# A change to a kernel

A Trainium2 kernel in Tile. Each change is traced through the code before it is run; then its result is given, and at the end why.

## The inputs

From the reference program:

~~~python
D_MODEL = 1024
BATCH = 1
SEQ = 256
DEPTH = 1
ATT_HEADS = 8
ATT_HEAD_DIM = 64
ATT_KV_GROUPS = 2
ATT_HPG = ATT_HEADS // ATT_KV_GROUPS
ATT_WIDTH = ATT_HEADS * ATT_HEAD_DIM
KV_WIDTH = ATT_KV_GROUPS * ATT_HEAD_DIM
N_BRANCH = 3
L_CMP = 32
STRIDE_CMP = 16
CMP_HIDDEN = 256
L_SEL = 64
N_SELECT = 16
N_FORCED_LOCAL = 2
FORCE_BONUS = 1000.0
WINDOW = 512
Q_BLOCK = 128
ROPE_THETA = 500000.0
ROPE_DIM = ATT_HEAD_DIM // 4
HG_HEADS = 4
HG_DK = 128
HG_DV = 128
HG_WIDTH = HG_HEADS * HG_DV
HG_CHUNK = 64
MIX_WIDTH = ATT_WIDTH + HG_WIDTH
IN_SIZES = (ATT_WIDTH, KV_WIDTH, KV_WIDTH, KV_WIDTH, KV_WIDTH, KV_WIDTH, KV_WIDTH,
            ATT_HEADS * N_BRANCH, HG_HEADS * HG_DK, HG_HEADS * HG_DK, HG_WIDTH, HG_WIDTH)
IN_WIDTH = sum(IN_SIZES)
N_EXPERTS = 32
TOP_K = 4
D_FF = 1024
SWIGLU_LIMIT = 7.0
SWIGLU_ALPHA = 1.702
MOE_BLOCK = 256
DN_ALPHA = (2 * DEPTH) ** 0.25
DN_BETA = (8 * DEPTH) ** -0.25
LN_EPS = 1e-5
RMS_EPS = 1e-6
F32 = jnp.float32
~~~

The reference program's inputs, by name, type and shape:

~~~text
x: float32 [1, 256, 1024]
positions: int32 [1, 256]
w_in: float32 [1, 1024, 3352]
pe_cmp: float32 [1, 32, 64]
w_ck1: float32 [1, 2048, 256]
w_ck2: float32 [1, 256, 64]
w_cv1: float32 [1, 2048, 256]
w_cv2: float32 [1, 256, 64]
hg_lb: float32 [2, 512]
hg_norm_g: float32 [1, 128]
w_o: float32 [1, 1024, 1024]
ln1_g: float32 [1, 1024]
ln1_b: float32 [1, 1024]
w_router: float32 [1, 1024, 32]
b_router: float32 [1, 32]
w_gate_up: float32 [1, 32, 1024, 2048]
b_gate_up: float32 [1, 32, 2048]
w_down: float32 [1, 32, 1024, 1024]
b_down: float32 [1, 32, 1024]
ln2_g: float32 [1, 1024]
ln2_b: float32 [1, 1024]
~~~

## The kernel

This version passes the check below. Parts that the changes do not touch are left out, as marked.

~~~python
from contextlib import ExitStack
import numpy as np
import concourse.bass as bass
import concourse.tile as tile
from concourse import mybir
from concourse._compat import with_exitstack
F32 = mybir.dt.float32
F32R = mybir.dt.float32r
BF16 = mybir.dt.bfloat16
I32 = mybir.dt.int32
U8 = mybir.dt.uint8
U32 = mybir.dt.uint32
AF = mybir.ActivationFunctionType
OP = mybir.AluOpType
AX = mybir.AxisListType
PSUM = bass.MemoryType.PSUM
P = 128
D = 1024
S = 256
KD = D // P
NEXP = 32
CAP = 64
FF = 1024
ALPHA = float(np.float32(2.0 ** 0.25))
LN_EPS = 1e-5
RMS_EPS = 1e-6
GELU = float(2.0 * np.sqrt(2.0 / np.pi))
SET_LN_EXP = 'natural_log_exp_and_others'
NPAGES = 26
LAX = 1
SCRATCH = 1024
NR = 4
AT_ALID = 8
AT_FALL = 16
AT_LN2 = 24
WARM = 30
GATE = {'wq0': 2.75, 'wq1': 5.75, 'wkg0': 8.75, 'wkg1': 11.5, 'wgh0': 14.5, 'wgh1': 17.5, 'wqa0': 20.25, 'wqa1': 23.25, 'wvs0': 26.25, 'wkv0': 29.0, 'wc00': 32.0, 'wc10': 35.0, 'wc01': 37.75, 'wc11': 40.75, 'wi0': 43.75, 'wi1': 46.5, 'wo2': 49.5, 'wo3': 61.75, 'wo0': 64.5, 'wo1': 69.75, 'bias': 86.0, 'xres': 87.5, 'ln1': 90.25, 'g0_0': 91.0, 'g0_1': 94.0, 'g0_2': 101.75, 'g0_3': 104.5, 'g0_4': 107.5, 'g0_5': 110.5, 'g0_6': 113.25, 'g0_7': 118.0, 'g1_0': 122.0, 'g1_1': 124.75, 'g1_2': 127.75, 'g1_3': 130.75, 'g1_4': 137.5, 'g1_5': 140.25, 'g1_6': 143.25, 'g1_7': 151.0, 'd0_0': 153.75, 'd0_1': 156.75, 'd0_2': 159.75, 'd0_3': 167.25}
RES = 4
MIX_AT = ('pcT', 'vh')
PRIO = {'splits': 1, 'proj': 50, 'out': 60, 'gates': 10, 'silu': 10, 'levels': 10, 'keys': 8, 'queries': 48, 'comp': 9, 'heads': 4, 'states': 11, 'tables': 3, 'biases': 30, 'sums': 29, 'norm': 3, 'g0': 49, 'g1': 3}
T_TAB = 12.0
POOL_BIAS = -0.5
NHI = 4
NWO = 1
HALVES = 0
UNIT = 2
KZ_AT = 'ps4'
WC_AT = 6
PARTS = ((4,), (5,), (6, 7))
ROUTER_AT = 'rec'
LAST = [(4, 512), (4, 512), (8, 256), (8, 256)]
LAST_ORDER = (("p", 0), ("a", 0), ("p", 1), ("p", 2), ("a", 1), ("a", 2))
SPLIT_2 = (768, 704)
ORDER = ('f', 'q', 'kg', 'gh', 'qa', 'vs', 'kvc', 'i')
C_ID, C_I4, C_SLOT, C_EXP, C_END = 0, 128, 160, 224, 256
B_INV, B_UPP, B_CMP, B_NEG, B_BLK, B_MSK, B_LB, B_PE, B_C2, B_WR, B_NG, B_BR, B_G1, B_B1, B_END = PK = (
    0, 8, 136, 168, 296, 304, 306, 314, 330, 586, 842, 970, 1002, 1010, 1018)
PK_NEXT = dict(zip(PK[:-1], PK[1:]))
TWO_PI = 6.283185307179586
PI_1 = 6.28125
PI_2 = float(np.float32(np.floor((TWO_PI - PI_1) * 2 ** 21) / 2 ** 21))
PI_3 = float(np.float32(TWO_PI - PI_1 - PI_2))
MAGIC = 1.5 * 2 ** 23
POLL = "poll"
class Clock:
    def __init__(self):
        self.at = {e: 0.0 for e in ("PE", "ACT", "DVE", "POOL", "SP", "DMA")}
        self.mem = {}
        self.same = {}
        self.end = 0.0
        self.tables = None
    def rect(self, ap):
        if getattr(ap.tensor, "_space", None) is None:
            return None
        size = mybir.dt.size(ap.dtype)
        pitch, rows = ap.ap[0]
        p0, lo = divmod(ap.offset, pitch) if pitch else (0, ap.offset)
        hi = lo + sum(abs(st) * (n - 1) for st, n in ap.ap[1:]) + 1
        return self.same.get(ap.tensor.name, ap.tensor.name), p0, p0 + rows, lo * size, hi * size
    def ready(self, ap):
        return self.look(ap, False)
    def look(self, ap, write, eng=None):
        r = self.rect(ap)
        t = 0.0
        if r:
            for q0, q1, lo, hi, w, rd, e in self.mem.get(r[0], ()):
                if q0 < r[2] and r[1] < q1 and lo < r[4] and r[3] < hi and (e != eng or not write and eng != "PE"):
                    t = max(t, w, rd if write else 0.0)
        return t
    def note(self, ap, w, rd, eng):
        r = self.rect(ap)
        if r:
            m = self.mem.setdefault(r[0], [])
            if w:
                m[:] = [x for x in m if not (r[1] <= x[0] and x[1] <= r[2] and r[3] <= x[2] and x[3] <= r[4])]
            m.append((*r[1:], w, rd, eng))
            del m[:-48]
    def dma(self, outs, ins):
        x = outs[0]
        t = max([self.at["SP"]] + [self.look(o, True) for o in outs])
        self.at["SP"] = t + .5
        self.at["DMA"] = max(self.at["DMA"], t + 1.5) + int(np.prod(x.shape)) * mybir.dt.size(x.dtype) / 360e3
        self.note(x, self.at["DMA"] + .9, 0.0, "DMA")
    def run(self, eng, cost, outs, ins, late=.12):
        t = self.at[eng]
        for x in ins:
            t = max(t, self.look(x, False, eng))
        for x in outs:
            t = max(t, self.look(x, True, eng))
        end = t + cost
        self.at[eng] = end
        for x in ins:
            self.note(x, 0.0, end + late, eng)
        for x in outs:
            self.note(x, end + late, 0.0, eng)
        self.end = max(self.end, end + late)
class Timed:
    def __init__(self, eng, name, clock):
        self.eng, self.name, self.clock = eng, name, clock
    def __getattr__(self, op):
        f = getattr(self.eng, op)
        def call(*args, **kw):
            r = f(*args, **kw)
            aps = [x for x in list(args) + [v for k, v in kw.items() if k != "accum_out"] if isinstance(x, bass.AP)]
            outs = aps[:1] + [kw[k] for k in ("accum_out",) if k in kw]
            size = lambda x: int(np.prod([n for _, n in x.ap[1:]]))
            if op == "dma_start":
                self.clock.dma(outs, aps[1:])
# ... lines 129 to 136 left out
            if self.name == "PE":
# ... lines 138 to 140 left out
                elif aps[2].dtype == F32:
                    cost = max(.43 if n < 96 else 0, .00167 * n)
                    if aps[1].ap[1][1] <= 64 and len(aps[1].ap) == 2:
                        cost /= 128 // aps[1].ap[1][1]
                else:
                    cost = max(n, 256) * .00042 if aps[2].dtype == F32R else n * .00042
            elif self.name == "ACT":
                cost = .1 + .00083 * n + (.1 if "accum_out" in kw else 0)
                fn = args[2] if op == "activation" else None
                for names, st in (((AF.Sigmoid,), "s"), ((AF.Sin,), "t"), ((AF.Exp, AF.Ln, AF.Square), "e")):
                    if fn in names and st != self.clock.tables:
                        cost += 1.28
                        self.clock.tables = st
            elif self.name == "DVE":
                two = len(aps) > 2 or op in ("tensor_tensor_scan", "scalar_tensor_tensor", "tensor_reduce", "copy_predicated")
# ... lines 156 to 162 left out
class Merge:
    def __init__(self, clock):
        self.clock = clock
        self.fired = {}
        self.streams = []
        self.now = 0.0
    def add(self, gen, prio):
        self.streams.append([prio, len(self.streams), gen, 0.0, None])
    def fire(self, name, after=0.0):
        self.fired[name] = max(self.clock.end, self.now) + after
    def run(self):
        live, idle = list(self.streams), 0
        self.streams = []
        while live:
            t = self.clock.at["PE"]
            key = lambda s: (max(s[3], t, self.fired[s[4]] if s[4] else 0.0), s[0], s[1])
            best = min((s for s in live if s[4] is None or s[4] in self.fired), key=key)
            self.now = key(best)[0]
            self.clock.end = 0.0
            try:
                r = next(best[2])
# ... lines 184 to 189 left out
                else:
                    best[3] = self.clock.end if r is None else r
            except StopIteration:
                live.remove(best)
            idle = idle + 1 if self.clock.end == 0.0 else 0
            assert idle < 5000, ([s[4] for s in live], self.now)
            live += self.streams
            self.streams = []
class Pages:
    def __init__(self, pool, n, clock):
        self.pool, self.clock = pool, clock
        self.tiles, self.kind = [None] * (n // 2), [None] * (n // 2)
        self.whole = list(range(n))
        self.part = {1024: [], 512: []}
        for pair in range(n // 2):
            self.renew(pair, "G")
    def renew(self, pair, kind):
        if self.kind[pair] != kind:
            self.kind[pair] = kind
            self.tiles[pair] = self.pool.tile([P, 4096], F32, name=f"page{pair}", tag=f"page{pair}")
            self.clock.same[self.tiles[pair].tensor.name] = f"page{pair}"
    def usable(self, kind="G"):
        return [pg for pg in self.whole if self.kind[pg // 2] == kind or pg ^ 1 in self.whole]
    def pairs(self):
        return [pg for pg in self.whole if pg ^ 1 in self.whole and self.whole.index(pg ^ 1) < self.whole.index(pg)]
    def halves(self):
        return 2 * len(self.usable()) + len(self.part[1024])
    def fits(self, n, whole=False):
        return bool(self.usable() or not whole and (len(self.part[1024]) >= max(1, n // 1024) or n == 512 and self.part[512]))
    def get(self, n, kind="G", last=False, near=None, apart=False):
        if n == 4096:
            two = self.pairs()
# ... lines 222 to 228 left out
        if n == 2048:
# ... lines 230 to 233 left out
            double = [pg for pg in ok if pg ^ 1 in self.whole]
            first = (double or single) if apart else (single or double)
            pg = near if near in ok else first[-1 if last else 0]
            self.whole.remove(pg)
            self.renew(pg // 2, kind)
            return (pg, 0, n)
        if not self.part[n]:
            up = self.get(2 * n, last=True)
            if up is None:
                return None
# ... lines 244 to 261 left out
    def ap(self, key):
        pg, o, n = key
        o += pg % 2 * 2048
        return self.tiles[pg // 2][:, o:o + n]
def shaped(ap, shape):
    n = int(np.prod(shape))
    names = "abcde"[:len(shape)]
    v = ap[:, :n]
    if len(shape) == 1:
        return v
    return v.rearrange(f"p ({' '.join(names)}) -> p {' '.join(names)}", **{c: s for c, s in zip(names[:-1], shape[:-1])})
@with_exitstack
def layer(ctx: ExitStack, tc: tile.TileContext, a: dict, out: bass.AP, dbg=None, n_exp=NEXP, cap_limit=CAP):
# ... lines 275 to 278 left out
    def dump(name, t):
        if dbg and name in dbg:
            sp.dma_start(dbg[name], t)
    const = ctx.enter_context(tc.tile_pool(name="const", bufs=1))
    page_pool = ctx.enter_context(tc.tile_pool(name="pages", bufs=1))
    psum = ctx.enter_context(tc.tile_pool(name="psum", bufs=1, space=PSUM))
    ctx.enter_context(tc.manual_schedule())
    pages = Pages(page_pool, NPAGES, clock)
    banks = [psum.tile([P, 512], F32, name=f"bank{i}") for i in range(8)]
# ... lines 288 to 290 left out
    def grab(n):
        free_banks.sort()
        if len(free_banks) < n or free_banks[n - 1][0] > mg.now + .2:
            return None
        ids = [free_banks.pop(0)[1] for _ in range(n)]
        bk = [banks[i] for i in ids]
        for i, b_ in zip(ids, bk):
            held[id(b_)] = i
        return bk
    def take(n):
        mg.now += 1e6
        return grab(n)
    def drop(*bk):
        for b_ in bk:
            free_banks.append((clock.look(b_, True), held.pop(id(b_))) if mg.now < 1e6 else (mg.now, held.pop(id(b_))))
    class Buf:
        def __init__(self, words, kind="G", key=None):
            self.key = key if key is not None else pages.get(words, kind)
            assert self.key is not None, "no page"
            self.ap = pages.ap(self.key)
        def v(self, *shape, dt=F32):
            ap = self.ap if dt == F32 else self.ap.bitcast(dt)
            return shaped(ap, shape) if shape else ap
        def free(self):
            pages.put(self.key)
            self.key = None
            pump()
    buf = lambda words, kind="G": Buf(words, kind)
    waiting = []
    def need(words, kind="G"):
        key = pages.get(words, kind)
        while key is None:
            waiting.append(words)
            yield POLL
            waiting.remove(words)
            key = pages.get(words, kind)
        return Buf(words, key=key)
    queue, loaded, mates = [], {}, {}
    fine = {f"d{n_exp - 1}_3": ((0, 4), (4, 6), (6, 8)), "wf1": ((0, 2), (2, 4))}
    def want(name, src, shape, kind="pre"):
        queue.append((name, src, shape, kind))
    held_back, aside = [], []
    def issuer():
        return aside.pop() if aside else sp
    def pump():
        while queue and not held_back:
            name, src, shape, kind = queue[0]
            if name == "pk":
                queue.pop(0)
# ... lines 340 to 342 left out
                continue
            whole = kind == "pre" or kind == "small" and shape[2] == 2048
            if waiting or mg.now < GATE.get(name, 0.0) or not pages.fits(shape[2] if kind == "small" else 2048, whole):
                return
            if "att1" not in mg.fired and kind != "small" and pages.halves() - 2 < (RES if GATE else (4, 10)[kind == "exp"]):
                return
            queue.pop(0)
            if kind == "small":
                rows, cols, words_ = shape
                bf = Buf(words_)
                loaded[name] = ([bf], bf.ap[:rows, words_ - cols:])
                sp.dma_start(loaded[name][1], src)
                continue
            if kind == "pre":
                bf = Buf(2048)
                loaded[name] = ([bf], bf.v(*shape))
                for t in range(2):
                    sp.dma_start(loaded[name][1][:, t], src[:, t])
                continue
            n = shape[0] // 2
            bufs = None
            if kind == "exp" and name[0] in "gd" and mates.get(name):
                other = mates[name][0]
                if int(name[-1]) % 2 == 0 and mg.now >= 1e6:
                    key = pages.get(4096)
                    if key is None and int(name[1:-2]) > LAX:
                        queue.insert(0, (name, src, shape, kind))
                        return
                    if key is not None:
                        queue.pop(0)
                        two = [Buf(0, key=(key[0] + i, 0, 2048)) for i in range(2)]
                        issuer().dma_start(pages.ap(key), mates[name][1])
                        for nm, b_ in zip((name, other), two):
                            loaded[nm] = ([b_], [shaped(b_.ap[:, o:], (n,) + tuple(shape[1:])) for o in (0, 1024)])
                        continue
                near = loaded[other][0][0].key[0] ^ 1 if other in loaded else None
                key = pages.get(2048, near=near, apart=near is None)
                bufs = key and [Buf(0, key=key)]
            if not bufs:
                bufs = [Buf(2048)] if pages.usable() else [Buf(1024), Buf(1024)]
            rows, rest = src.shape[0], tuple(shape[1:])
            for u, v in fine.get(name, ((0, shape[0]),) if len(bufs) == 1 else ((0, n), (n, 2 * n))):
                for b_, lo in zip(bufs, (0, n)):
# ... lines 386 to 390 left out
            loaded[name] = (bufs, [at(z, 0) for z in bufs] if len(bufs) == 2 else [at(bufs[0], 0), at(bufs[0], n * int(np.prod(rest)))])
    def piece(name, lo, hi):
        views = loaded[name][1]
        n = views[0].shape[1]
        return views[lo // n][:, lo % n:(hi - 1) % n + 1]
    def done(name):
        for z in loaded.pop(name)[0]:
            z.free()
    def have(name):
        if name not in loaded:
            pump()
        return name in loaded
    small = lambda name, shape, dt=F32, rows=P: const.tile([rows] + list(shape), dt, name=name)
    scratch = {"early": [buf(1024), 0, {}], "late": [None, 0, {}]}
    def brief(name, shape, when="early"):
        z = scratch[when]
        n = int(np.prod(shape))
        if name not in z[2]:
            z[2][name] = z[1]
            z[1] += n
            assert z[1] <= 1024
        if z[0] is None:
            z[0] = buf(1024)
        o = z[2][name]
        return shaped(z[0].ap[:, o:o + n], shape)
    def mm(o, l, r, start, stop):
        pe.matmul(o, l, r, start=start, stop=stop, skip_group_check=True)
    def mm3(o, l, r, start, stop):
        for n, (u, v) in enumerate(((0, 0), (0, 1), (1, 0))):
            mm(o, l[u], r[v], start and n == 0, stop and n == 2)
    def tr(o, i_, idn=None):
        pe.transpose(o, i_, ident if idn is None else idn)
    def vec(n):
        d, p_ = max(clock.at["DVE"], mg.now) + .00104 * n, max(clock.at["POOL"], mg.now) + .0022 * n
        return dve if d <= p_ + POOL_BIAS else pool
    def split(t, z, eng=None):
        hi, lo = z
        act.copy(hi, t)
        (eng or vec(int(np.prod(t.shape[1:])))).tensor_tensor(lo, t, hi.bitcast(F32), OP.subtract)
        return z
    PROJ = {"f": ("wf", 512, "fm", "w_f"), "gh": ("wgh", 512, "tm", "w_gh"), "q": ("wq", 512, "fm", "w_q"),
# ... lines 432 to 449 left out
    def ring_add(b_):
        ring.append(b_)
        spare.extend([(b_, 0), (b_, 1024)])
    def ring_get(words, find=False):
        for b_, o in spare:
            if words == 1024 or (b_, 1024 - o) in spare:
                z = b_.v(dt=F32R)[:, o:o + 1024] if words == 1024 else b_.v(dt=F32R)
                if not find:
                    spare.remove((b_, o))
                    if words == 2048:
                        spare.remove((b_, 1024 - o))
                return z, [(b_, o)] if words == 1024 else [(b_, 0), (b_, 1024)]
        return None
    for _ in range(NHI):
# ... lines 464 to 481 left out
    def want_gate_up(e):
        for k in range(KD):
            src, shape = a["w_gu"][e, k // 2, :, k % 2 * 2048:k % 2 * 2048 + 2048].rearrange("p (j f) -> p j f", j=2), (2, FF)
            mates[f"g{e}_{k}"] = (f"g{e}_{k ^ 1}", a["w_gu"][e, k // 2])
            want(f"g{e}_{k}", src, shape, "exp")
    def want_down(e):
        for k in range(4):
            if e == n_exp - 1:
                shape = LAST[k]
                src = a["w_dl"][k].rearrange("p (a d) -> p a d", a=shape[0])
            else:
                src, shape = a["w_dn"][e, k // 2, :, k % 2 * 2048:k % 2 * 2048 + 2048].rearrange("p (a d) -> p a d", a=2), (2, 1024)
                mates[f"d{e}_{k}"] = (f"d{e}_{k ^ 1}", a["w_dn"][e, k // 2])
            want(f"d{e}_{k}", src, shape, "exp")
# ... lines 496 to 521 left out
        per = 8 if cols == 256 else 4
# ... lines 523 to 533 left out
    def words(i):
        return 2048 if i >= n_proj else 2048 // UNIT
    def make_parts(i):
        nm, w, sl, off, uc, cols, last = units[i]
        z, part_bufs[i] = ring_get(words(i))
        parts[i] = split(piece(f"{w}{sl}", off, off + uc), [shaped(z[:, o:], (uc, cols)) for o in (0, words(i) // 2)])
        if last:
            done(f"{w}{sl}")
    def splits():
        for i in range(4 if UNIT == 2 else 3, len(units)):
            nm, w, sl, off, uc, cols, last = units[i]
            while not have(f"{w}{sl}") or not ring_get(words(i), True) or i - n_done[0] >= (
                    99 if i < n_proj else NWO + 2 * ("ps7" in mg.fired)):
                yield POLL
            yield max(clock.ready(piece(f"{w}{sl}", off, off + uc)), clock.look(ring_get(words(i), True)[0], True))
            make_parts(i)
            yield
    def unit_done(i):
        parts.pop(i)
        spare.extend(part_bufs.pop(i))
        n_done[0] += 1
        trim()
    def trim():
        n = NWO + 2 * ("ps7" in mg.fired)
        while "proj" in mg.fired and len(ring) > n and (z := ring_get(2048)):
            z[1][0][0].free()
            ring.remove(z[1][0][0])
    def parts_ready(i):
        return max(clock.ready(parts[i][0]), clock.ready(parts[i][1]))
# ... lines 563 to 605 left out
    i3 = small("i3", [NEXP], BF16, 96)
# ... lines 607 to 646 left out
    def rope(t, n, cos, sin, shape, nm):
        x1, x2 = t[..., 0:8], t[..., 8:16]
        pr = [shaped(brief(f"rp{j}", [64]), shape[1:])[:shape[0]] for j in range(4)]
        dve.tensor_tensor(pr[0], x1, cos, OP.mult)
        dve.tensor_tensor(pr[1], x2, sin, OP.mult)
        dve.tensor_tensor(pr[2], x2, cos, OP.mult)
        dve.tensor_tensor(pr[3], x1, sin, OP.mult)
        dve.tensor_tensor(x1, pr[0], pr[1], OP.subtract)
        dve.tensor_tensor(x2, pr[2], pr[3], OP.add)
    bgu3 = small("bgu3", [2 * FF], BF16, 96)
    bdn3 = small("bdn3", [D], BF16, 96)
# ... lines 658 to 689 left out
        hg.update(kk=kk)
# ... lines 691 to 711 left out
    def gates_b():
# ... lines 713 to 722 left out
        hg.update(b=b)
        AB = (yield from need(1024))
# ... lines 725 to 731 left out
    def gates_k():
        yield "b"
        kh = (yield from need(1024))
        bl = hg["b"].v(16, 64)
        hg["kh"] = kh
        vec(1024).tensor_tensor(kh.v(16, 64), bl[:, :, 63:64].to_broadcast([P, 16, 64]), bl, OP.subtract)
        yield
        act.activation(kh.v(), kh.v(), AF.Exp)
        yield
        dve.tensor_tensor(kh.v(), kh.v(), hg["kk"].v(), OP.mult)
        mg.fire("kh")
    def queries_h():
        yield "q"
        qf = Buf(0, key=(qf_late[0], 0, 1024))
        hg["qf"] = qf
        for j in range(2):
            act.copy(qf.v(4, S)[:, 2 * j:2 * j + 2, :], res_bank["q"][j].rearrange("p (h t) -> p h t", h=2))
        drop(*res_bank["q"])
        mg.fire("qf")
    LEV = (0, 32, 16, 8, 4, 2, 1)
    Rb = {}
    def level_prep():
        yield "b"
        b = hg["b"].v(4, S)
        for li, n in enumerate(LEV):
# ... lines 757 to 762 left out
            R = Rb[li].v(4, S)
# ... lines 764 to 808 left out
    def mix_page(j):
        yield MIX_AT[j]
        mix[j] = (yield from need(2048, "R"))
        mg.fire(f"mix{j}")
    def mix_out(j, dst, src):
        hi, lo = (mix[j].v(2, 4, S, dt=F32R)[(slice(None), u) + dst] for u in range(2))
        act.copy(hi, src)
        dve.tensor_tensor(lo, src, hi.bitcast(F32), OP.subtract)
# ... lines 817 to 920 left out
        at_.update(kHL=kHL)
# ... lines 922 to 955 left out
        at_.update(qT=qT, qS=qS)
# ... lines 957 to 982 left out
    def values():
        yield "vs"
        vsb = (yield from need(512))
        at_["vsb"] = vsb
        for t in range(2):
            act.copy(vsb.v(2, 4, 64)[:, t], res_bank["vs"][t][:, :256].rearrange("p (j d) -> p j d", j=4))
        drop(*res_bank["vs"])
        mg.fire("vsb")
# ... lines 991 to 1011 left out
        yield max(clock.ready(v) for kv in range(2) for i in range(2) for v in loaded[f"wc{kv}{i}"][1])
# ... lines 1013 to 1134 left out
    def head_pair(t, j):
# ... lines 1136 to 1176 left out
        PT = PTb.v(2, 2, S)
# ... lines 1178 to 1186 left out
        for r in range(2):
            src = bk[r][:, :2 * n].rearrange("p (a s) -> p a s", a=2)
            if r == 0:
                act.copy(PT[:, r, :, :n], src)
            else:
                dve.tensor_copy(PT[:, r, :, :n], src)
        drop(*bk)
        yield
# ... lines 1195 to 1204 left out
        for bi in range(2):
            for c in range(t + 1):
                for r in range(2):
                    mm(oT[r * 64:r * 64 + 64, j * 128:(j + 1) * 128], vsb[:, c, bi * 2 + g, :],
                       PT[:, r, bi, c * 128:(c + 1) * 128], j == 0 and bi == 0 and c == 0, False)
        PTb.free()
        mg.fire(f"pv{t * 4 + j}")
        if j == 3:
            yield "pcT"
            for jj in range(4):
                mm(oT[:, jj * 128:(jj + 1) * 128], at_["vcb"].v(8, 64)[:, 2 * jj:2 * jj + 2, :].rearrange("p a b -> p (a b)"),
                   at_["pcT"][:, t * 128:(t + 1) * 128], False, True)
            yield
            yield "mix0"
            mix_out(0, (slice(None), slice(t * 128, (t + 1) * 128)), oT.rearrange("p (j t) -> p j t", j=4))
            drop(oT)
            mg.fire(f"att{t}")
            if t == 1:
                for z in ("vsb", "vcb", "scb"):
                    at_[z].free()
    h1b, swz = {}, []
    Wt = small("Wt", [2, NEXP])
    rk1 = small("rk1", [2, NEXP])
    lg = small("lg", [2, NEXP])
    oh = small("oh", [2, 4, NEXP], BF16)
    gbuf = [small(f"G{j}", [2, 2, CAP]) for j in range(2)]
    def router_sums():
        yield ROUTER_AT
# ... lines 1233 to 1236 left out
        h1b.update(rsum=rsum, gb1=gb1, wr1=wr1)
        tmp, ones = brief("rtmp", [KD, NEXP]), brief("ones", [128], "late")
        sums = brief("sums", [2, NEXP], "late")
        pool.memset(ones, 1.0)
        fm = lambda c: col_of(c)[:, :, None].to_broadcast([P, KD, NEXP])
        pool.tensor_tensor(tmp, wr, fm(B_B1), OP.mult)
        pool.tensor_tensor(wr1v, wr, fm(B_G1), OP.mult)
# ... lines 1244 to 1249 left out
        while (bk := grab(1)) is None:
            yield POLL
        mm(bk[0][:, :2 * NEXP], ones, sums.rearrange("p a e -> p (a e)"), True, True)
        yield
        dve.tensor_tensor(rsum[:, 0, :], bk[0][:, :NEXP], br, OP.add)
# ... lines 1255 to 1257 left out
    def out_proj():
# ... lines 1259 to 1261 left out
        h1b["pm"] = bk
        def chunk(i, t, q, start, stop):
            c = units[i][2] * 2 + units[i][3]
            mm3(bk[t * 2 + q], tuple(mix[c // 4].v(2, 4, S, dt=F32R)[:, v, c % 4, t * 128:(t + 1) * 128] for v in range(2)),
                tuple(z[:, 0, q * 512:(q + 1) * 512] for z in parts[i]), start, stop)
        for u in range(4):
# ... lines 1268 to 1271 left out
            for t in range(2):
                for q in range(2):
                    chunk(i, t, q, u == 0, False)
                yield
            unit_done(i)
        mix[1].free()
        for us in PARTS:
            for t in range(2):
                yield f"att{t}"
                for q in range(2):
                    for u in us:
# ... lines 1283 to 1285 left out
                        yield parts_ready(i)
                        chunk(i, t, q, False, u == 7)
                    if u == 7:
                        mg.fire(f"pm{t}{q}")
# ... lines 1290 to 1293 left out
    def norm_route(t):
# ... lines 1295 to 1307 left out
        for q in range(2):
# ... lines 1309 to 1311 left out
            for u in range(2):
                cs = slice(q * 512 + u * 256, q * 512 + u * 256 + 256)
                dve.scalar_tensor_tensor(hp[:, cs], hp[:, cs], ALPHA, pm[q][:, u * 256:u * 256 + 256], OP.mult, OP.add)
            yield clock.ready(hp[:, q * 512:q * 512 + 256])
            for u in range(2):
                for c in range(2):
# ... lines 1318 to 1326 left out
        for k in range(KD - 2):
            mm(pl[:, :96], hT[:, k, :], wr1[:, k * NEXP:k * NEXP + 96], k == 0, False)
        r = clock.ready(hT[:, KD - 2:, :])
        dve.bn_aggr(mv, stt)
        act.activation(rs, mv[:, 1:2], AF.Ln, bias=eps[:, 0:1])
# ... lines 1332 to 1334 left out
        for k in range(KD - 2, KD):
            mm(pl[:, :96], hT[:, k, :], wr1[:, k * NEXP:k * NEXP + 96], False, k == KD - 1)
        if t == 0:
            h1b["hT"][0].free()
        r = clock.ready(pl[:, :96])
        dve.tensor_tensor(nmr, nmu, rs, OP.mult)
        for q in range(2):
            qs = slice(q * 512, (q + 1) * 512)
            act.activation(hp[:, qs], hp[:, qs], AF.Identity, bias=nmr, scale=rs)
        yield r
# ... lines 1345 to 1361 left out
        for u in range(t + 1):
            for j in range(4):
                mm(pk_[:, :NEXP], oneb if u < t else uppb, oh[:, u, j, :], u == 0 and j == 0, u == t and j == 3)
        dve.scalar_tensor_tensor(rk1[:, t, :], pk_[:, :NEXP], 1.0, mf, OP.add, OP.mult)
        G = gbuf[0]
        dve.tensor_tensor(G[:, t], slots1[:, None, :].to_broadcast([P, 2, CAP]),
                          rk1[:, t, 0:2, None].to_broadcast([P, 2, CAP]), OP.is_equal)
        mg.fire(f"rk{t}")
        drop(pl, pk_)
        h1b[f"tw{t}"] = (ts, tw)
    def gained(o, z, k):
        gb1 = h1b["gb1"]
        if k % 2:
            act.activation(o, z, AF.Identity, bias=gb1[:, KD + k:KD + k + 1], scale=gb1[:, k:k + 1])
        else:
            dve.tensor_scalar(o, z, gb1[:, k:k + 1], gb1[:, KD + k:KD + k + 1], OP.mult, OP.add)
    def gather_first(t):
# ... lines 1379 to 1385 left out
        for k in range(KD):
            mm(pg[k // 4][:, (k % 4) * 128:(k % 4 + 1) * 128], h1b["h1"].v(2, D)[:, t, k * 128:(k + 1) * 128],
               gbuf[0][:, t].rearrange("p e s -> p (e s)"), k % 4 == 0 and t == 0, t == 1)
            if t == 0 and k % 2:
                yield 0.0
        mg.fire(f"g{t}")
# ... lines 1392 to 1403 left out
        swzb = Buf(0, key=scratch["late"][0].key)
        swz.extend([swzb.v(4, 2, 128)[:, j] for j in range(2)])
        h1b["small"] = [swzb.v(8, 128)[:, j] for j in range(4, 8)]
    def start():
        act.preload_act_table_set(SET_LN_EXP)
        for c in range(4):
            xs.append(split(xbuf[c].v(2, S), [z.v(4, 2, S, dt=F32R)[:, c] for z in xbufs], dve))
            xbuf[c].free()
            if c == 0:
                make_parts(0)
                make_parts(1)
            if c == 1:
                make_parts(2)
                if UNIT == 2:
                    make_parts(3)
# ... lines 1419 to 1428 left out
    def release():
        yield "att1"
        yield "rsum"
        pg_, o, _ = pkb.key
        h1b["wk"] = [Buf(0, key=k) for k in (scratch["early"][0].key, (pg_, o, 512), (pg_, o + 512, 512))]
    mg.add(release(), 0)
    def milestones():
        yield "kh"
        mg.fire("levels_half", 20.0)
        yield "AB"
        mg.fire("bias", 5.0)
    def gates():
        for t in sorted(set(GATE.values())):
            yield t
            pump()
# ... lines 1444 to 1453 left out
    dve, act, pe, pool, sp = nc.vector, nc.scalar, nc.tensor, nc.gpsimd, nc.sync
    acc = take(4)
    alid, *sbuf = h1b["small"][:3]
    sbuf = [shaped(z, (2, CAP)) for z in sbuf]
    pool.tensor_scalar(alid, ident, ALPHA, None, OP.mult)
    xgb = h1b["xg"].v(KD, 128)
    def slots_of(cols, j):
        m = cols.shape[2]
        for t in range(2):
            dve.tensor_tensor(gbuf[j][:, t, :m], slots1[:, None, :].to_broadcast([P, m, CAP]),
                              cols[:, t, :, None].to_broadcast([P, m, CAP]), OP.is_equal)
        return gbuf[j][:, :, :m]
    def gather(xg, G, gains=False):
        n = G.shape[2] * CAP
        for q in range(2):
            bk = take(1)
            for t in range(2):
                for k in range(4):
                    mm(bk[0][:, k * 128:k * 128 + n], h1[:, t, (4 * q + k) * 128:(4 * q + k + 1) * 128],
                       G[:, t].rearrange("p e s -> p (e s)"), k == 0 and t == 0, t == 1)
            if gains:
                for k in range(4):
                    gained(xg[:, 4 * q + k, :], bk[0][:, k * 128:k * 128 + n], 4 * q + k)
            else:
                act.copy(xg[:, 4 * q:4 * q + 4, :n], bk[0].rearrange("p (a b) -> p a b", a=4)[:, :, :n])
            drop(*bk)
    def weights_of(col, w, j):
        for t in range(2):
            dve.tensor_scalar(sbuf[j][:, t, :], slots1, col[:, t, :], w[:, t, :], OP.is_equal, OP.mult)
        return sbuf[j]
    def scatter_lhs(sz, sw):
        bk = take(1)
        for t in range(2):
            for q in range(2):
                mm(bk[0][q * 64:q * 64 + 64, t * 128:(t + 1) * 128], sw[:, t, :], ident, t == 0, True)
        dve.tensor_copy(sz.rearrange("p a b -> p (a b)"), bk[0][:, :256])
        drop(*bk)
    def gate_up(xg, wg, i3e, ga, sg_, ks=range(KD)):
        hb = take(2)
        n = FF // 2
        ones_ = i3e.to_broadcast([96, CAP])
        for k in (-1, *ks):
            w_ = wg(k) if k >= 0 else None
            for j in range(2):
                for q in range(2):
                    o = hb[j][q * 64:q * 64 + 64, :n]
                    if k < 0:
                        c0 = j * FF + q * n
                        mm(o, ones_, bgu3[:, c0:c0 + n], True, False)
                    else:
                        mm(o, xg[:, k, :], w_[j][:, q * n:(q + 1) * n], False, k == ks[-1])
        dve.tensor_scalar(ga, hb[0][:, :n], 7.0, None, OP.min)
        act.activation(sg_, ga, AF.Sigmoid, scale=1.702)
        dve.tensor_tensor(sg_, sg_, ga, OP.mult)
        dve.tensor_scalar(ga, hb[1][:, :n], 7.0, -7.0, OP.min, OP.max)
        drop(*hb)
        dve.scalar_tensor_tensor(ga, ga, 1.0, sg_, OP.add, OP.mult)
    def turn(act_, dst):
        bk = take(1)
        n = act_.shape[1] // 128
        for c in range(n):
            tr(bk[0][:, c * 128:(c + 1) * 128], act_[:, c * 128:(c + 1) * 128])
        aT = shaped(dst, (n, 128))
        act.copy(aT, bk[0][:, :n * 128].rearrange("p (c s) -> p c s", c=n))
        drop(*bk)
        return [aT[:, c, q * 64:q * 64 + 64] for q in range(2) for c in range(n)]
    def down(wd, i3e, aT, y):
        bk = take(1)
        py = bk[0]
        for q in range(2):
            mm(py[q * 64:q * 64 + 64, :], i3e.to_broadcast([96, CAP]), bdn3[:, q * 512:(q + 1) * 512], True, False)
        for fc in range(8):
            w_ = wd(fc)
            for q in range(2):
                mm(py[q * 64:q * 64 + 64, :], aT[fc], w_[:, q * 512:(q + 1) * 512], False, fc == 7)
        act.copy(y, py)
        drop(*bk)
    def down_last(e, i3e, dsts, sz, aT):
        st = [small(f"bnb{t}", [4, 6]) for t in range(2)]
        groups = [(c0, c1, d_) for (c0, c1), d_ in zip(((0, 512), (512, 768), (768, 1024)), dsts)]
        def product(i):
            c0, c1, dst = groups[i]
            n = c1 - c0
            bk = take(1)
            py = bk[0][:, :n]
            mm(py[:64], i3e.to_broadcast([96, CAP]), bdn3[:, c0:c1], True, False)
            for u in range(4):
                for h in range(2):
                    fc = 2 * u + h
                    k = fc % 4 if i == 0 else fc
                    w_ = piece(f"d{e}_{fc // 4 if i == 0 else i + 1}", k, k + 1)[:, 0, :]
                    mm(py[h * 64:h * 64 + 64], aT[fc], w_, h == 1 and u == 0, u == 3)
            act.copy(dst, py)
            drop(*bk)
        def add(i):
            c0, c1, src = groups[i]
            n = c1 - c0
            for t in range(2):
                mm(acc[t * 2 + c0 // 512][:, c0 % 512:c0 % 512 + n], sz[:, t, :], src, False, True)
            for t in range(2):
                for v in range(c0 // 256, c1 // 256):
                    dve.bn_stats(st[t][:, v, :], acc[t * 2 + v // 2][:, v % 2 * 256:v % 2 * 256 + 256])
        for f_, i in LAST_ORDER:
            (product if f_ == "p" else add)(i)
        return st
    def combine(sz, y, first=False):
        for t in range(2):
            for q in range(2):
                rows = slice(q * 64, q * 64 + 64)
                mm(acc[t * 2 + q], sz[rows, t, :], y[rows, :], first, False)
    def spread(rows, use, which=range(4)):
        for c in which:
            bk = take(1)
            mm(bk[0], ident[:4, c:c + 1].to_broadcast([4, P]), rows, True, True)
            use(c, bk[0])
            drop(*bk)
    def gain_bias(c, z):
        for t in range(2):
            hs = h1[:, t, c % 2 * 512:c % 2 * 512 + 512]
            dve.tensor_tensor(hs, hs, z, OP.add if c // 2 else OP.mult)
    def fallback():
        wb = [buf(2048) for _ in range(2)]
        szb, xb, wkb = buf(512), buf(1024), [buf(512) for _ in range(4)]
        held_back.clear()
        aside.extend([act] * 8)
        sz, xg, (ga, sg_, aT, y) = szb.v(2, 128), xb.v(KD, 128), [z.v() for z in wkb]
        col, wcol, i3e = small("xcol", [2, 1]), small("xwcol", [2, 1]), small("xi3", [1], BF16, 96)
        with tc.If(most > cap_limit):
            with tc.For_i(0, n_exp, 1) as ei:
                eds = bass.ds(ei, 1)
                dve.tensor_copy(col, rk1[:, :, eds])
                dve.tensor_copy(wcol, Wt[:, :, eds])
                dve.tensor_copy(i3e, i3[:, eds])
                n = [0]
                def wg(k):
                    w_ = wb[n[0] % 2].v()
                    n[0] += 1
                    sp.dma_start(w_, a["w_gu"][eds, k // 2, :, k % 2 * 2048:k % 2 * 2048 + 2048].rearrange("a p f -> p (a f)"))
                    return [w_[:, :FF], w_[:, FF:]]
                def wd(fc):
                    if fc % 2 == 0:
                        n[0] += 1
                    w_ = wb[n[0] % 2].v(2, 1024)
                    if fc % 2 == 0:
                        sp.dma_start(w_, a["w_dn"][eds, fc // 4, :, fc % 4 * 1024:fc % 4 * 1024 + 2048].rearrange("e p (a d) -> p (e a) d", a=2))
                    return w_[:, fc % 2, :]
                for rd in range(1, S // CAP):
                    dve.tensor_scalar(col, col, -float(CAP), None, OP.add)
                    gather(xg, slots_of(col, 0))
                    scatter_lhs(sz, weights_of(col, wcol, 0))
                    gate_up(xg[:, :, :CAP], wg, i3e, ga, sg_)
                    down(wd, i3e, turn(ga, aT), y)
                    combine(sz, y)
        return wb + [szb, xb] + wkb
    cntf, cnt = small("cntf", [1]), small("cnt", [1], I32)
    def count():
        bk = take(1)
        for t in range(2):
            for j in range(4):
                mm(bk[0][:, :NEXP], oneb, oh[:, t, j, :], t == 0 and j == 0, t == 1 and j == 3)
        dve.tensor_reduce(cntf, bk[0][:, :NEXP], AX.X, OP.max)
        drop(*bk)
        dve.tensor_copy(cnt, cntf)
    def wg_of(e):
        used = []
        def wg(k):
            if used:
                done(used.pop())
            nm = f"g{e}_{k}"
            assert have(nm), nm
            used.append(nm)
            return [v[:, 0] for v in loaded[nm][1]]
        wg.used = used
        return wg
    def wd_of(e):
        used = []
        def wd(fc):
            if fc % 2 == 0 and used:
                done(used.pop())
            nm = f"d{e}_{fc // 2}"
            assert have(nm), nm
            if fc % 2 == 0:
                used.append(nm)
            return loaded[nm][1][fc % 2][:, 0]
        wd.used = used
        return wd
    def neighbours(names):
        at = {loaded[nm][0][0].key[0]: i for i, nm in enumerate(names)}
        return tuple(at[pg] for pg in sorted(at, key=lambda pg: (pg ^ 1 not in at, min(at[pg], at.get(pg ^ 1, 99)), at[pg])))
    w0, w1, w2 = [z.v() for z in h1b["wk"]]
    act_, sg_, aTb, y = w0[:, :512], w0[:, 512:], w1, w2
    pump()
    for e in range(n_exp):
        end = e == n_exp - 1
        if e == AT_FALL:
            most = nc.values_load(cnt[0:1, 0:1], min_val=0, max_val=S)
            spare = fallback()
            pump()
        sw = weights_of(rk1[:, :, e:e + 1], Wt[:, :, e:e + 1], e % 2)
        pair = e % 2 == 1 and not end
        if pair:
            G = slots_of(rk1[:, :, e + 1:e + 3], e // 2 % 2)
        xg = xgb[:, :, (e % 2) * CAP:(e % 2 + 1) * CAP]
        i3e = i3[:, e:e + 1]
        wg = wg_of(e)
        gate_up(xg, wg, i3e, act_, sg_, neighbours([f"g{e}_{k}" for k in range(KD)]) if e < 3 else range(KD))
        done(wg.used.pop())
        if e in (2, 3):
            assert have("ln1")
            spread(loaded["ln1"][1], gain_bias, (2 * e - 4, 2 * e - 3))
        if e == 3:
            done("ln1")
        if e == AT_LN2:
            assert have("ln2")
            lnp = loaded["ln2"][0][0].v(2, D)
            spread(loaded["ln2"][1], lambda c, z: act.copy(lnp[:, c // 2, c % 2 * 512:c % 2 * 512 + 512], z))
        if e == AT_FALL - 1:
            held_back.append(e)
        if e:
            wd = wd_of(e - 1)
            down(wd, i3[:, e - 1:e], aT, y)
            done(wd.used.pop())
        else:
            scatter_lhs(swz[0], sw)
        aT = turn(act_, aTb)
        if e:
            scatter_lhs(swz[e % 2], sw)
        if e == 2:
            count()
        if e == min(AT_ALID, n_exp - 1):
            for t in range(2):
                for q in range(2):
                    mm(acc[t * 2 + q], alid, h1[:, t, q * 512:(q + 1) * 512], False, False)
        if e == AT_FALL + 1:
            for z in spare:
                z.free()
        if pair:
            gather(xgb, G, e == 1)
        if e:
            combine(swz[(e - 1) % 2], y, e == 1)
    act.preload_act_table_set(SET_LN_EXP)
    st = down_last(e, i3e, (y, sg_[:, :256], sg_[:, 256:]), swz[e % 2], aT)
    res = buf(2048).v(2, D)
    ov = out[0].rearrange("(t p) d -> p t d", p=P)
    mv, rs, nb = small("mvb", [2, 2]), small("rsb", [2]), small("nb", [2])
    for t in range(2):
        dve.bn_aggr(mv[:, t], st[t])
    act.activation(rs, mv[:, :, 1], AF.Ln, bias=eps[:, 0:1])
    act.activation(rs, rs, AF.Exp, scale=-0.5)
    dve.scalar_tensor_tensor(res[:, 1, :512], acc[2], mv[:, 1, 0:1], lnp[:, 0, :512], OP.subtract, OP.mult)
    dve.scalar_tensor_tensor(nb, mv[:, :, 0], -1.0, rs, OP.mult, OP.mult)
    for t, c0, z in ((1, SPLIT_2[1], act_), (0, SPLIT_2[0], aTb)):
        z = z[:, :D - c0]
        act.activation(z, acc[2 * t + 1][:, c0 - 512:], AF.Identity, bias=nb[:, t:t + 1], scale=rs[:, t:t + 1])
        pool.tensor_tensor(z, z, lnp[:, 0, c0:], OP.mult)
        pool.tensor_tensor(res[:, t, c0:], z, lnp[:, 1, c0:], OP.add)
    for t in (1, 0):
        for a0, a1 in ((0, 512), (512, SPLIT_2[t])):
            if not t or a0:
                dve.scalar_tensor_tensor(res[:, t, a0:a1], acc[t * 2 + a0 // 512][:, a0 % 512:a0 % 512 + a1 - a0], mv[:, t, 0:1],
                                         lnp[:, 0, a0:a1], OP.subtract, OP.mult)
            dve.scalar_tensor_tensor(res[:, t, a0:a1], res[:, t, a0:a1], rs[:, t:t + 1], lnp[:, 1, a0:a1], OP.mult, OP.add)
            if a0 == 0:
                sp.dma_start(ov[:, t, :512], res[:, t, :512])
        sp.dma_start(ov[:, t, 512:], res[:, t, 512:])
def constants():
    i = np.arange(P)
    c = np.zeros((P, C_END), np.float32)
    c[:, C_ID:C_ID + 128] = np.eye(P)
    c[:, C_I4:C_I4 + 32] = (i[:, None] % 32) == np.arange(32)[None, :]
    c[:, C_SLOT:C_SLOT + 64] = np.arange(1, 65)
    c[:, C_EXP:C_EXP + 32] = np.arange(32)
    b = np.zeros((P, B_LB), np.float32)
    b[:, B_INV:B_INV + 8] = np.float32(500000.0) ** (-np.arange(0, 16, 2, dtype=np.float32) / np.float32(16))
    b[:, B_UPP:B_UPP + 128] = i[:, None] < i[None, :]
    for t in range(2):
        for k in range(15):
            b[:, B_CMP + t * 16 + k] = 16 * k + 31 <= t * 128 + i
    b[:, B_NEG:B_NEG + 128] = np.where(i[None, :] <= i[:, None], 0.0, -1e30)
    for h in range(8):
        b[:, B_BLK + h] = (i // 16 == h) & (i % 16 < 15)
    b[32:, B_MSK], b[64:, B_MSK + 1] = -1.0, -1.0
    lv = np.zeros((P, 7, 128), np.uint8)
    s, t = i[:, None], i[None, :]
    lv[:, 0, :] = s == t
    for li, n in enumerate((32, 16, 8, 4, 2, 1)):
        lv[:, li + 1, :] = (s // (2 * n) == t // (2 * n)) & (s % (2 * n) < n) & (t % (2 * n) >= n)
    return c, b, lv
def arrange(i):
    n = {k: np.asarray(v) for k, v in i.items()}
    fm = lambda w: w.reshape(KD, P, -1).transpose(1, 0, 2)
    w_in = n["w_in"][0]
    at = lambda *r: fm(np.concatenate([w_in[:, u:v] for u, v in r], axis=1))
    a = {}
    a["cst"], cols, lvl = constants()
    a["xT"] = n["x"][0].T.reshape(KD, P, S).transpose(1, 0, 2)
    a["xtm"] = n["x"][0].reshape(2, P, D).transpose(1, 0, 2)
    pos = n["positions"][0]
    pc = np.zeros((P, 3), pos.dtype)
    pc[:, 0:2] = pos.reshape(2, P).T
    for g in range(2):
        pc[g * 16:g * 16 + 15, 2] = pos[31::16]
    a["ipk"] = np.concatenate([lvl.reshape(P, -1).view(np.int32), pc], axis=1)
    a["w_f"], a["w_q"], a["w_i"] = at((1816, 2328)), at((1304, 1816)), at((2328, 2840))
    a["w_kvc"], a["w_vs"] = at((512, 768)), at((896, 1024), (1152, 1280))
    a["w_kg"], a["w_qa"], a["w_gh"] = at((768, 896), (1024, 1152), (1280, 1304)), at((0, 512)), at((2840, 3352))
    for k in ("w_ck1", "w_cv1"):
        a[k] = n[k][0].reshape(16, P, 256).transpose(1, 0, 2)
    a["w_o"] = fm(n["w_o"][0])
    row = lambda v: np.broadcast_to(v, (P, v.shape[-1]))
    small = [cols, n["hg_lb"].reshape(2, 4, P).transpose(2, 0, 1), n["pe_cmp"][0].reshape(16, 2, 64).transpose(1, 2, 0).reshape(P, 16),
             np.stack([n[k][0].reshape(2, P, 64).transpose(1, 0, 2) for k in ("w_ck2", "w_cv2")], axis=1), fm(n["w_router"][0]),
             row(n["hg_norm_g"][0]), row(n["b_router"][0]), n["ln1_g"][0].reshape(KD, P).T, n["ln1_b"][0].reshape(KD, P).T]
    a["pk"] = np.concatenate([s.reshape(P, -1) for s in small], axis=1)
    for k in ("ln1", "ln2"):
        a[k] = np.concatenate([n[k + "_g"][0], n[k + "_b"][0]]).reshape(4, 512)
    gu, dn = n["w_gate_up"][0], n["w_down"][0]
    a["w_gu"] = gu.reshape(NEXP, 4, 2, P, 2 * FF).transpose(0, 1, 3, 2, 4).reshape(NEXP, 4, P, 4 * FF)
    a["w_dn"] = dn.reshape(NEXP, 2, 4, P, D).transpose(0, 1, 3, 2, 4).reshape(NEXP, 2, P, 4 * D)
    dl = dn[-1].reshape(8, P, D).transpose(1, 0, 2)
    a["w_dl"] = np.stack([z.reshape(P, 2048) for z in (dl[:, :4, :512], dl[:, 4:, :512], dl[:, :, 512:768], dl[:, :, 768:])])
    quarters = lambda v: v.reshape(NEXP, 4, -1).transpose(1, 0, 2).reshape(P, -1)
    a["bias"] = np.concatenate([quarters(n["b_gate_up"][0]), quarters(n["b_down"][0])], axis=1)
    return {k: np.ascontiguousarray(v) for k, v in a.items()}
def kernel(**inputs):
    import concourse.bacc as bacc
    from concourse.bass_utils import run_bass_kernel_spmd
    arrays = {f"in_{k}": v for k, v in arrange(inputs).items()}
    nc = bacc.Bacc("TRN2", target_bir_lowering=False, num_devices=1, dynamic_dma_scratch_size=SCRATCH)
    a = {k[3:]: nc.dram_tensor(k, v.shape, mybir.dt.from_np(v.dtype), kind="ExternalInput").ap() for k, v in arrays.items()}
    out = nc.dram_tensor("out_0_dram", (1, S, D), F32, kind="ExternalOutput").ap()
    with tile.TileContext(nc) as tc:
        layer(tc, a, out)
    r = run_bass_kernel_spmd(nc, [arrays], core_ids=[0])
    return r.results[0]["out_0_dram"]
~~~

## The check

Each version is built for the chip and then run in the instruction-level simulator with its race detector on. The run must end, and the outputs must be finite and agree with the reference within bounds. A version can fail by a data race, a semaphore race, a deadlock, NaN or inf, wrong values, a read of memory that it has not written, or a refusal by the build. The simulator fills memory that was never written with NaN and refuses most reads of bytes that still belong to an earlier tile. Tile gives a tile its slot at its first write; tiles of one tag take their slots in the order in which the code first writes them, while other ready work may be reordered; a deadlock over slots is found when the kernel is built.

## Change 1, to the kernel above

~~~diff
--- before.py
+++ after.py
@@ -49,7 +49,7 @@
 PARTS = ((4,), (5,), (6, 7))
 ROUTER_AT = 'rec'
 LAST = [(4, 512), (4, 512), (8, 256), (8, 256)]
-LAST_ORDER = (("p", 0), ("a", 0), ("p", 1), ("p", 2), ("a", 1), ("a", 2))
+LAST_ORDER = (("p", 0), ("p", 1), ("a", 0), ("p", 2), ("a", 1), ("a", 2))
 SPLIT_2 = (768, 704)
 ORDER = ('f', 'q', 'kg', 'gh', 'qa', 'vs', 'kvc', 'i')
 C_ID, C_I4, C_SLOT, C_EXP, C_END = 0, 128, 160, 224, 256
@@ -1517,12 +1517,14 @@
         act.copy(aT, bk[0][:, :n * 128].rearrange("p (c s) -> p c s", c=n))
         drop(*bk)
         return [aT[:, c, q * 64:q * 64 + 64] for q in range(2) for c in range(n)]
-    def down(wd, i3e, aT, y):
+    def down(wd, i3e, aT, y, half=lambda: None):
         bk = take(1)
         py = bk[0]
         for q in range(2):
             mm(py[q * 64:q * 64 + 64, :], i3e.to_broadcast([96, CAP]), bdn3[:, q * 512:(q + 1) * 512], True, False)
         for fc in range(8):
+            if fc == 4:
+                half()
             w_ = wd(fc)
             for q in range(2):
                 mm(py[q * 64:q * 64 + 64, :], aT[fc], w_[:, q * 512:(q + 1) * 512], False, fc == 7)
@@ -1535,21 +1537,32 @@
             c0, c1, dst = groups[i]
             n = c1 - c0
             bk = take(1)
-            py = bk[0][:, :n]
-            mm(py[:64], i3e.to_broadcast([96, CAP]), bdn3[:, c0:c1], True, False)
-            for u in range(4):
-                for h in range(2):
-                    fc = 2 * u + h
-                    k = fc % 4 if i == 0 else fc
-                    w_ = piece(f"d{e}_{fc // 4 if i == 0 else i + 1}", k, k + 1)[:, 0, :]
-                    mm(py[h * 64:h * 64 + 64], aT[fc], w_, h == 1 and u == 0, u == 3)
+            chunk = lambda fc: piece(f"d{e}_{fc // 4 if i == 0 else i + 1}", fc % 4 if i == 0 else fc, (fc % 4 if i == 0 else fc) + 1)[:, 0, :]
+            if i == 0:
+                py = bk[0][:, :n // 2]
+                for q in range(2):
+                    mm(py[q * 64:q * 64 + 64], i3e.to_broadcast([96, CAP]), bdn3[:, q * 256:q * 256 + 256], True, False)
+                for fc in range(8):
+                    for q in range(2):
+                        mm(py[q * 64:q * 64 + 64], aT[fc], chunk(fc)[:, q * 256:q * 256 + 256], False, fc == 7)
+            else:
+                py = bk[0][:, :n]
+                mm(py[:64], i3e.to_broadcast([96, CAP]), bdn3[:, c0:c1], True, False)
+                for fc in range(8):
+                    h = fc % 2
+                    mm(py[h * 64:h * 64 + 64], aT[fc], chunk(fc), fc == 1, fc > 5)
             act.copy(dst, py)
             drop(*bk)
         def add(i):
             c0, c1, src = groups[i]
             n = c1 - c0
-            for t in range(2):
-                mm(acc[t * 2 + c0 // 512][:, c0 % 512:c0 % 512 + n], sz[:, t, :], src, False, True)
+            if i == 0:
+                for t, q in ((0, 0), (1, 1), (0, 1), (1, 0)):
+                    rows = slice(q * 64, q * 64 + 64)
+                    mm(acc[t * 2][:, q * 256:q * 256 + 256], sz[rows, t, :], src[rows], False, True)
+            else:
+                for t in range(2):
+                    mm(acc[t * 2 + 1][:, c0 - 512:c1 - 512], sz[:, t, :], src, False, True)
             for t in range(2):
                 for v in range(c0 // 256, c1 // 256):
                     dve.bn_stats(st[t][:, v, :], acc[t * 2 + v // 2][:, v % 2 * 256:v % 2 * 256 + 256])
@@ -1671,13 +1684,23 @@
             held_back.append(e)
         if e:
             wd = wd_of(e - 1)
-            down(wd, i3[:, e - 1:e], aT, y)
+            if end:
+                fin = [buf(512).v() for _ in range(2)]
+                aTs = []
+                def ready():
+                    aTs.extend(turn(act_, fin[0]))
+                    scatter_lhs(swz[e % 2], sw)
+                down(wd, i3[:, e - 1:e], aT, y, ready)
+                aT = aTs
+            else:
+                down(wd, i3[:, e - 1:e], aT, y)
             done(wd.used.pop())
         else:
             scatter_lhs(swz[0], sw)
-        aT = turn(act_, aTb)
-        if e:
-            scatter_lhs(swz[e % 2], sw)
+        if not end:
+            aT = turn(act_, aTb)
+            if e:
+                scatter_lhs(swz[e % 2], sw)
         if e == 2:
             count()
         if e == min(AT_ALID, n_exp - 1):
@@ -1692,7 +1715,7 @@
         if e:
             combine(swz[(e - 1) % 2], y, e == 1)
     act.preload_act_table_set(SET_LN_EXP)
-    st = down_last(e, i3e, (y, sg_[:, :256], sg_[:, 256:]), swz[e % 2], aT)
+    st = down_last(e, i3e, (fin[1][:, :256], sg_[:, :256], sg_[:, 256:]), swz[e % 2], aT)
     res = buf(2048).v(2, D)
     ov = out[0].rearrange("(t p) d -> p t d", p=P)
     mv, rs, nb = small("mvb", [2, 2]), small("rsb", [2]), small("nb", [2])
~~~

### Trace

1. The diff, hunk by hunk.
- Hunk 1: `LAST_ORDER` becomes p0, p1, a0, p2, a1, a2; this changes the order of bank use and of writes to `acc`.
- Hunk 2: `down` gains a callback `half`, called before `fc == 4`.
- Hunk 3: `product(0)` is relaid: `py` is [128, 256], partition half q holds columns q·256 onward. `product(1)` and `product(2)` get a flat loop.
- Hunk 4: `add(0)` becomes four matmuls with 64-row operands into `acc[0]` and `acc[2]`; the other adds index `acc[t*2+1]`.
- Hunk 5: for e = 31, two new `buf(512)` (`fin`); `turn` and `scatter_lhs` move inside `down` for expert 30.
- Hunk 6: the destination of group 0 becomes `fin[1][:, :256]` in place of `y`.

2. Banks. `acc` holds 4, leaving 4 free. With `down` holding one, `ready` takes one in `turn`, drops it, then takes one in `scatter_lhs`. At most 2 are held, so `take` succeeds. The start flag in `scatter_lhs` (`t == 0`) lands in another bank than `py`, so the open group of `down` keeps its written-bits.

3. Operands in `ready`. `act_` was written by `gate_up` for e = 31 above the call. `turn` writes `fin[0]`, while fc 4 to 7 of `down` read the parameter `aT`, views of `aTb` from e = 30; these are different bytes. `scatter_lhs` writes `swz[1]`; the later `combine` reads `swz[0]`. The last reader of `swz[1]` was `combine` at e = 30, earlier in program order. `aTs` holds 8 views when `aT = aTs` runs. `fin[0]` is fully written (4 × 128 columns) before `down_last` reads it.

4. Pages for `fin`. Can `Buf` hit "no page"? At that point `done(wg.used.pop())` has freed the last gate page and called `pump`. The tail loads are d30_0..3 and d31_0..3, at most 8 of 26 pages, so pages freed by g31 remain. `get` and `put` are partly left out, so the exact page is not determined. The later `res = buf(2048)` comes after four more pages are freed by `down`.

5. `product(0)`. `LAST[0]` is (4, 512), so n = 2 and each view is (2, 512). For fc = 0: `piece("d31_0", 0, 1)` is `views[0][:, 0:1]`. For fc = 3: `views[1][:, 1:2]`. For fc = 7: `piece("d31_1", 3, 4)`, which `arrange` fills from `dl[:, 4:, :512]`, chunk 7. `chunk(fc)[:, q*256:...]` pairs with `bdn3[:, q*256:...]`. Each half starts its group with the bias matmul on its own two quadrants, then accumulates 8 chunks. All matmuls of a half use full-height or 96-row operands starting at partition 0. `py` is [128, 256] and `fin[1][:, :256]` matches in shape.

6. `product(1)` and `product(2)`. Old flags: start at `h == 1 and u == 0`, which is fc = 1; stop at `u == 3`, which is fc 6 and 7. New flags `fc == 1` and `fc > 5` are identical, and the name `d31_{i+1}` with k = fc is as before. Moving p1 ahead of a0 writes `sg_[:, :256]`, which a0 does not read.

7. Values of `add(0)`. `scatter_lhs` writes the same slot-by-token matrix into both partition halves, so `sz[rows, t, :]` is valid for q = 0 and 1. `src[0:64]` holds columns 0–255 and `src[64:128]` columns 256–511, which go to `acc[t*2][:, q*256:...]`. The written-bits of `acc` were set by the full-bank `combine` at e = 1, so start False accumulates. For i = 1: `acc[t*2+1][:, 0:256]`; for i = 2: `[:, 256:512]`, as the old index gave. The arithmetic agrees with the old version.

8. Row tiles in `add(0)`. The line is `mm(acc[t * 2][:, q * 256:q * 256 + 256], sz[rows, t, :], src[rows], False, True)`. By hand:
- m1 (t 0, q 0): rows 0–63, bank `acc[0]`, columns 0–255.
- m2 (t 1, q 1): rows 64–127, bank `acc[2]`, columns 256–511.
- m3 (t 0, q 1): rows 64–127, bank `acc[0]`, columns 256–511.
- m4 (t 1, q 0): rows 0–63, bank `acc[2]`, columns 0–255.
The stationary operand is [64, 128], so every output covers all 128 partitions, four quadrants. The Trainium skill page "TensorE: Matmul & The Clock Gate" states that the row position follows the operands' start partition and that matmuls in different row groups run concurrently, starting a few nanoseconds apart. So m1 and m3 are different row tiles writing one bank, and so are m2 and m4.

9. Is that pairing allowed? The Trainium skill page "PSUM — Partial Sum Buffer" states that different row tiles may not access one bank at the same time, that software must synchronize them, and that a different address in the same bank and quadrant still collides. Disjoint columns therefore do not help. In the old code this pattern was avoided: `combine` sends q = 0 and q = 1 to `acc[t*2]` and `acc[t*2+1]`, so each bank sees one row tile, and the old `add` used all 128 rows.

10. Does anything order m1 against m3? All four read `sz` and `src`, whose waits are met at m1 or m2; their outputs do not overlap in bytes, so no data dependency lies between them. Tile gives two TensorE instructions queue order only. The interleaved order offers a partial argument: m3 shares rows with m2 and follows it, and matmuls end in program order, so m1 has ended by the time m2 has. But back-to-back matmuls overlap the drain of one with the fill of the next, so m3 starting after m2 streams is not a completion signal for m1's writes, nor m4 for m2's: m4 is on rows 0–63, directly overlaps m3 in time, and waits for nothing from m2. No semaphore or drain stands between either pair. The same holds against the earlier `combine` write to `acc[0]` from rows 0–63, though `product(0)` and `product(1)` lie between them with full-height matmuls.

11. Remaining places. `bn_stats` for i = 0 reads `acc[t*2]` after the writes, as tracked cross-engine dependencies. The final use of `aTb` and `act_` as scratch follows their last readers. `y` is no longer reused by `down_last`, which removes one write-after-read wait and adds no hazard.

12. Weighing. Shapes, flags, first writes and values close in steps 2 to 7. The one open fault is the pair of row tiles writing `acc[0]`, and again `acc[2]`, with a single matmul between them and no wait; it is emitted on every run. The interleave narrows the overlap in time but is not a synchronization. A page shortage is a remote second. The forecast is a PSUM bank conflict reported as a data race in `add(0)`.

Verdict before the run: it fails with a data race (chance of passing: 35 in 100).

### Result

The version failed with a data race.

~~~text
PsumBankConflict: PSUM bank conflict (core 0): PE WRITE(bank6_85) and the earlier PE WRITE(bank6_85) both use PSUM bank 6, partitions 0-31, and nothing orders them: the earlier instruction is PE instruction #3625 and engine PE is only synchronized with PE instructions through #3614. PSUM collision: two Tensor Engine matmuls from different row tiles (stationary operands at SBUF partitions 0 and 64, tiling mode 64x128) write the same PSUM bank quadrant (partitions 0-127 and 0-127) without ordering. The PE array runs different row tiles of one tiling mode concurrently; on trn2 this is NRT error 1004 (PSUM_COLLISION) at 4 or more fp32 columns per matmul and silently wrong sums at 1-2 columns.
Prior Instruction I-5175 :  PE Matmult wait:S[Activation_49]>=379 out=[dt.float32@bank6_85_set:[[512, 128], [1, 256]]] in=[dt.float32@page2_1387_set+2560:[[4096, 64], [1, 256]], dt.float32@page12_78_set+1280:[[4096, 64], [1, 128]]] start_tensor_calc=False stop_tensor_calc=True tile_size=(64, 128) tile_position=(0, 0) 
Current Instruction I-5177 :  PE Matmult out=[dt.float32@bank6_85_set+256:[[512, 128], [1, 256]]] in=[dt.float32@page2_1387_set+264704:[[4096, 64], [1, 256]], dt.float32@page12_78_set+263424:[[4096, 64], [1, 128]]] start_tensor_calc=False stop_tensor_calc=True tile_size=(64, 128) tile_position=(64, 0)  update:S[PE_49]+=3
~~~

## Trying a fix

Steps 8 to 10 found this: PE instruction #3625 (I-5175, rows 0–63) is m1, and I-5177 (+256 columns, tile_position (64, 0)) is m3, both in bank 6. Zero-padding the halves of `src` lets one 128-row matmul per token tile replace each pair.

~~~diff
--- before.py
+++ after.py
@@ -1552,16 +1552,15 @@
                     h = fc % 2
                     mm(py[h * 64:h * 64 + 64], aT[fc], chunk(fc), fc == 1, fc > 5)
-            act.copy(dst, py)
+            if i == 0:
+                for q in range(2):
+                    act.copy(dst[q * 64:q * 64 + 64, q * 256:q * 256 + 256], py[q * 64:q * 64 + 64])
+            else:
+                act.copy(dst, py)
             drop(*bk)
         def add(i):
             c0, c1, src = groups[i]
             n = c1 - c0
-            if i == 0:
-                for t, q in ((0, 0), (1, 1), (0, 1), (1, 0)):
-                    rows = slice(q * 64, q * 64 + 64)
-                    mm(acc[t * 2][:, q * 256:q * 256 + 256], sz[rows, t, :], src[rows], False, True)
-            else:
-                for t in range(2):
-                    mm(acc[t * 2 + 1][:, c0 - 512:c1 - 512], sz[:, t, :], src, False, True)
+            for t in range(2):
+                mm(acc[t * 2 + c0 // 512][:, c0 % 512:c0 % 512 + n], sz[:, t, :], src, False, True)
             for t in range(2):
                 for v in range(c0 // 256, c1 // 256):
@@ -1687,4 +1686,5 @@
             if end:
                 fin = [buf(512).v() for _ in range(2)]
+                pool.memset(fin[1], 0.0)
                 aTs = []
                 def ready():
@@ -1716,5 +1716,5 @@
             combine(swz[(e - 1) % 2], y, e == 1)
     act.preload_act_table_set(SET_LN_EXP)
-    st = down_last(e, i3e, (fin[1][:, :256], sg_[:, :256], sg_[:, 256:]), swz[e % 2], aT)
+    st = down_last(e, i3e, (fin[1], sg_[:, :256], sg_[:, 256:]), swz[e % 2], aT)
     res = buf(2048).v(2, D)
     ov = out[0].rearrange("(t p) d -> p t d", p=P)
~~~

Each `add(0)` output now has one writer over all 128 rows, as in the passing version, so no two row tiles meet. `fin[1]` already holds 512 words: the memset clears all of them, then two copies fill the diagonal halves, and the zero blocks add nothing. The new write order between GpSimd and ScalarE is tracked by Tile. The remaining risk is a fault in the moved `turn` or the page use that the first stop hid; that looks small. Chance of passing: 88 in 100.

The patched version passed the check.

The pass confirms the cure: each add to `acc[0]` and `acc[2]` is one matmul over all 128 rows, so both pairs of row tiles are gone and the relaid `product(0)` gives right values. The patched version was not run on a chip. It gives up the 64-row operands in `add(0)`, and group 0 now needs two copies and a memset. The callback and the new `LAST_ORDER` stay.

## Why change 1 failed

The rule that decides the case is in the message and in the Trainium skill page "PSUM — Partial Sum Buffer": different row tiles of one tiling mode must not write one bank and quadrant unsynchronized. The chip is exposed too, though whether the intervening matmul hides the overlap there is not run. Before the change, the 128-row operands of `add` protected these lines: each bank got one row tile per add.

The trace in hindsight. Steps 8 to 10 decided it. The second pair, m2 and m4 on `acc[2]`, is not reported, the check failing at the first; the patched version removes it as well.

Four claims are false. Step 1 numbers six hunks where the diff prints five: `product` and `add` share one. Step 1 also says that the new `LAST_ORDER` changes the order of writes to `acc`. The adds still run as a0, a1, a2; only p1 moves ahead of a0. Step 4: "after four more pages are freed by `down`". `wd` frees three loads, at fc 2, 4 and 6; the fourth goes at `done(wd.used.pop())` after `down` returns. The last sentence of step 10 says that nothing orders the earlier `combine` write either. I-5175 waits on Activation, because its `src` is written by the `act.copy` of `product(0)`; that copy follows matmuls issued after `combine`, so the `combine` write is ordered, and the message names I-5175 instead.

Step 4 also rested on the partly left-out `get` and `put`; the passing run, which keeps both `buf(512)` and `buf(2048)`, settles that the pages suffice. That run also bears out the values of steps 5 and 6. The claim of step 7 for the 64-row form of `add(0)` is not run, since the patched version replaces that form.

To carry over. When a change cuts matmul operands to partition ranges that start in different row groups (here 0 and 64), list the output bank and quadrants of each matmul. Two row tiles of one tiling mode writing one bank and quadrant need a cure such as separate banks, a wait or an explicit drain, or one matmul over all rows with the unused blocks zeroed; disjoint columns or one matmul of that mode in between do not order them.
